# A change to a kernel

A Trainium2 kernel in Tile for eight cores. Each change is traced through the code before it is run; then its result is given, and at the end why.

## The inputs

From the reference program:

~~~python
D_MODEL = 1024
BATCH = 1
SEQ = 256
DEPTH = 2
CTX_LEN = 256
GRID_W = 64
N_MIXERS = 2
N_HGRN = (DEPTH + 1) // 2
N_MAMBA = DEPTH // 2
EPS = 1e-6
HG_HEADS = 8
HG_KDIM = 128
HG_VDIM = D_MODEL // HG_HEADS
HG_KEY = HG_HEADS * HG_KDIM
HG_CHUNK = 16
HG_IN = 3 * HG_KEY + 2 * D_MODEL
HG_SPLITS = [HG_KEY, HG_KEY + D_MODEL, 2 * HG_KEY + D_MODEL, 3 * HG_KEY + D_MODEL]
MB_EXPAND = 2
MB_INNER = MB_EXPAND * D_MODEL
MB_HEADDIM = 64
MB_HEADS = MB_INNER // MB_HEADDIM
MB_GROUPS = 8
MB_HPG = MB_HEADS // MB_GROUPS
MB_STATE = 128
MB_GN = MB_GROUPS * MB_STATE
MB_CONV = 3
MB_CONV_CH = MB_INNER + 2 * MB_GN
MB_CHUNK = 64
MB_IN = MB_INNER + MB_CONV_CH + 2 * MB_HEADS
D_FF = 2816
kernel_name = 'hybrid_hgrn2_mamba2_prefix_dit'
_drawn_inputs = setup_float32
def setup_float32(seed: int = 0) -> dict:
    key = jax.random.key(0)
    ks = jax.random.split(key, 24)
    nrm = lambda k, shape, s: jax.random.normal(k, shape, jnp.float32) * s
    D = D_MODEL
    dt0 = jnp.exp(jax.random.uniform(ks[15], (N_MAMBA, 2, MB_HEADS), jnp.float32)
                  * (math.log(0.1) - math.log(0.001)) + math.log(0.001))
    return {
        'x': nrm(ks[0], (BATCH, SEQ, D), 1.0),
        'c': nrm(ks[1], (BATCH, D), 1.0),
        'ctx': nrm(ks[2], (BATCH, CTX_LEN, D), 1.0),
        'c_ctx': nrm(ks[3], (D,), 1.0),
        'ada_w': nrm(ks[4], (DEPTH, D, 6 * D), D ** -0.5),
        'ada_b': nrm(ks[5], (DEPTH, 6 * D), 0.02),
        'pre_norm': 1.0 + nrm(ks[6], (DEPTH, 2, D), 0.05),
        'post_norm': 1.0 + nrm(ks[7], (DEPTH, 2, D), 0.05),
        'hg_w_in': nrm(ks[8], (N_HGRN, D, HG_IN), D ** -0.5),
        'hg_w_out': nrm(ks[9], (N_HGRN, D, D), D ** -0.5),
        'hg_norm': 1.0 + nrm(ks[10], (N_HGRN, D), 0.05),
        'hg_lb_logits': nrm(ks[11], (2, N_HGRN + 1, HG_KEY), 0.5),
        'mb_w_in': nrm(ks[12], (N_MAMBA, D, MB_IN), D ** -0.5),
        'mb_conv_w': nrm(ks[13], (N_MAMBA, MB_CONV, MB_CONV_CH), MB_CONV ** -0.5),
        'mb_conv_b': nrm(ks[14], (N_MAMBA, MB_CONV_CH), 0.02),
        'mb_dt_bias': dt0 + jnp.log(-jnp.expm1(-dt0)),
        'mb_a_log': jnp.log(jax.random.uniform(ks[16], (N_MAMBA, 2, MB_HEADS), jnp.float32, 1.0, 16.0)),
        'mb_d': 1.0 + nrm(ks[17], (N_MAMBA, MB_HEADS), 0.1),
        'mb_norm': 1.0 + nrm(ks[18], (N_MAMBA, MB_INNER), 0.05),
        'mb_w_out': nrm(ks[19], (N_MAMBA, MB_INNER, D), MB_INNER ** -0.5),
        'ffn_w_up': nrm(ks[20], (DEPTH, D, 2 * D_FF), D ** -0.5),
        'ffn_conv_w': nrm(ks[21], (DEPTH, 3, 3, D_FF), 1.0 / 3.0),
        'ffn_conv_b': nrm(ks[22], (DEPTH, D_FF), 0.02),
        'ffn_w_down': nrm(ks[23], (DEPTH, D_FF, D), D_FF ** -0.5),
    }
def setup_float32(seed=0):
    import zlib
    import numpy as np
    out = dict(_drawn_inputs(seed))
    spreads = {}
    factors = {'mb_conv_b': 6.017, 'mb_d': 19.395, 'ffn_conv_b': 5.205}
    for name, (base, spread) in spreads.items():
        noise = np.random.default_rng([zlib.crc32(name.encode()), seed]).standard_normal(out[name].shape)
        drawn = base * np.exp(spread * noise) if base else spread * noise
        out[name] = jnp.asarray(drawn.astype(out[name].dtype))
    for name, factor in factors.items():
        out[name] = (out[name] * factor).astype(out[name].dtype)
    return out
def setup_inputs():
    return {k: jnp.asarray(v).astype(jnp.bfloat16) for k, v in setup_float32(0).items()}
~~~

## The kernel

This version passes the check below. Parts that the changes do not touch are left out, as marked.

~~~python
import ml_dtypes
import numpy as np
import concourse.bass as bass
from concourse import mybir
BF = mybir.dt.bfloat16
F32 = mybir.dt.float32
U8 = mybir.dt.uint8
AF = mybir.ActivationFunctionType
OP = mybir.AluOpType
ALL = ("core_a", "core_b", "hbm")
EPS = 1e-6
GROUPS = [list(range(8))]
def input_shard_spec():
    return {
        "c": (None, ALL),
        "c_ctx": (ALL,),
        "ada_w": (None, ALL, None),
        "hg_norm": (None, ALL),
        "hg_lb_logits": (None, None, ALL),
        "ffn_conv_w": (None, None, None, ALL),
        "ffn_conv_b": (None, ALL),
        "mb_norm": (None, ALL),
        "mb_d": (None, ALL),
        "mb_dt_bias": (None, None, ALL),
        "mb_a_log": (None, None, ALL),
    }
def _constants():
# ... lines 28 to 69 left out
def kernel(tc, ins, outs):
    from contextlib import ExitStack
    E = mybir.EngineType
    with ExitStack() as ctx:
        ctx.enter_context(tc.manual_schedule(engines={E.Activation, E.Pool, E.SP, E.PE, E.DVE}))
        _kernel(ctx, tc, ins, outs)
def _kernel(ctx, tc, ins, outs):
    from contextlib import ExitStack
    nc = tc.nc
    V, S, PE, G, SY = nc.vector, nc.scalar, nc.tensor, nc.gpsimd, nc.sync
# ... lines 80 to 82 left out
    def new_phase(name):
        phase[0].close()
        phase[0] = ExitStack()
        phase[1] = phase[0].enter_context(tc.sbuf_pool(name=name, bufs=1, reuse_waits="tile"))
    pp = ctx.enter_context(tc.psum_pool(name="pp", bufs=8))
    ncount = [0]
    def W(shape, dt, tag, name=None):
        ncount[0] += 1
        return wp.tile(shape, dt, name=name or f"{tag}_{ncount[0]}", tag=tag)
    def A(shape, dt, tag, bufs=None):
        ncount[0] += 1
        return phase[1].tile(shape, dt, name=f"{tag}_{ncount[0]}", tag=tag, bufs=bufs)
    def P(name, dt=F32, shape=None):
        ncount[0] += 1
        return pp.tile(shape or ([128, 512] if dt == F32 else [128, 1024]), dt, name=f"ps_{name}_{ncount[0]}", tag="ps")
    def mm(out, lhsT, rhs, start=True, stop=True, skip=False):
        return PE.matmul(out, lhsT=lhsT, rhs=rhs, start=start, stop=stop, skip_group_check=skip)
    def bc(apv, n):
        return apv.unsqueeze(len(apv.shape)).to_broadcast([*apv.shape, n])
    new_phase("phA")
    T_EXP, T_SILU, T_SIG = "natural_log_exp_and_others", "silu_and_others", "sigmoid_and_others"
# ... lines 104 to 115 left out
    K = lambda n: cst[:, off[n][0]:off[n][0] + off[n][1]]
# ... lines 117 to 121 left out
    hgw = W([128, 8, 5, 128], BF, "w12")
    hgs = ins["hg_w_in"][0].rearrange("(k p) (s h c) -> s p k h c", p=128, s=5, h=8)
    xown = A([64, 1024], BF, "xown")
    msk = W([128, 256], U8, "msk")
    hd = W([128, 20], BF, "hd")
    S.dma_start(out=pc1[:, 0:1], in_=ins["c"].rearrange("o p -> p o"))
    SY.dma_start(out=adaw[:, 0, 0:2048], in_=ins["ada_w"][0, :, 0:2048])
    SY.dma_start(out=cst[:, 0:256], in_=cbf_d[:, 0:256])
    S.dma_start(out=pc1[:, 1:2], in_=ins["c_ctx"].rearrange("(p o) -> p o", o=1))
    SY.dma_start(out=xnat[:, 2:4, :], in_=ins["ctx"][0].rearrange("(i p) c -> p i c", p=128))
    SY.dma_start(out=xnat[:, 0:2, :], in_=ins["x"][0].rearrange("(i p) c -> p i c", p=128))
    S.preload_act_table_set(T_SILU)
    G.dma_start(out=p1[32:128, :], in_=row(ins["ada_b"][:]))
    G.dma_start(out=p1[0:32, :], in_=row(ins["pre_norm"][:]))
    G.dma_start(out=p2[0:1, :], in_=ins["hg_norm"][:, :])
    G.dma_start(out=p2[1:5, :], in_=ins["hg_lb_logits"].rearrange("d i c -> (d i) c"))
    G.dma_start(out=p2[65:97, :], in_=row(ins["post_norm"][:]))
    pid = SY.partition_id()
    def load_hgw(si):
        SY.dma_start(out=hgw[:, :, si, :], in_=hgs[si][:, :, bass.ds(pid, 1), :].rearrange("p k h c -> p k (h c)"))
    V.memset(scr[:, 2], 0.0)
    att = A([128, 2, 4, 128], BF, "att")
# ... lines 144 to 151 left out
    V.memset(epst[:, 1:2], 1.0)
    upv = ins["ffn_w_up"].rearrange("l (k p) (h c) -> l h p k c", p=128, h=2)
    dnv = ins["ffn_w_down"].rearrange("l (r c) n -> l r c n", r=8)
    mbv = ins["mb_w_in"][0].rearrange("(k p) c -> p k c", p=128)
    mbov = ins["mb_w_out"][0].rearrange("(r p) c -> p r c", p=128)
    def pace(after):
        SY.dma_start(out=pcs[:, 0:after.shape[-1]], in_=after)
    def load_up(l, up, h):
        SY.dma_start(out=up[:, :, h, :], in_=upv[l, h][:, :, bass.ds(pid * 352, 352)])
    def load_da(da, l, mt, a, b):
        SY.dma_start(out=da[:, mt, a:b], in_=dnv[l, a:b, mt * 128:mt * 128 + 128, :].rearrange("r p n -> p r n"))
    def load_db(db, l, a, b):
        SY.dma_start(out=db[:, a:b], in_=dnv[l, a:b, 256:352, :].rearrange("r p n -> p r n"))
    def load_mbw(mbw, o, n, src):
        SY.dma_start(out=mbw[:, :, o:o + n], in_=mbv[:, :, bass.ds(src, n)])
    MA = 32
    MC = (0, MA, 96, 192)
    modp = [W([128, 8, b - a], F32, f"modp{a}") for a, b in zip(MC, MC[1:])]
    mods = W([128, 192], F32, "mods")
    NPX = ((0, 1), (1, 3), (3, 5), (5, 8))
# ... lines 172 to 175 left out
    def hpk(st, k):
        i = next(i for i, (a, b) in enumerate(NPX) if a <= k < b)
        return hps[st][i][:, :, k - NPX[i][0], :]
# ... lines 179 to 187 left out
    def gather(dst, src, pat="R p f -> S p R f"):
        sem = sems.pop()
        i = cc.remote_dma_broadcast_einops(dst, src, remote_sem=sem, repeat=pat)
        cc.wait_inc(sem, i, acquire=[dst])
    def a2a(dst, src, pat="R p S f -> S p R f"):
        sem = sems.pop()
        i = cc.remote_dma_broadcast_einops(dst, src, remote_sem=sem, rearrange=pat)
        cc.wait_inc(sem, i, acquire=[dst])
    def warm(n, cols=512):
        pw = P("warm")
        for _ in range(n):
            mm(pw[:, 0:cols], zer[:], cst[:, 0:cols])
# ... lines 200 to 203 left out
    def ada(part):
        c0, c1 = MC[part:part + 2]
        pa = P("ada")
        for j in range(c0 // 2, c1 // 2):
            o = j * 2 - c0
            mm(pa[:, o:o + 2], adaw[:, j // 48, (j % 48) * 128:(j % 48) * 128 + 128], sct[:])
        return pa
    def ada_take(part, pa):
        c0, c1 = MC[part:part + 2]
        if part == 0:
            tp1 = P("tp1", BF)
            PE.transpose(tp1[:, 0:128], p1[:, :], ident)
            V.tensor_copy(p1T[:], tp1[:, 0:128])
        mo = A([128, c1 - c0], F32, f"mo{part}")
        V.scalar_tensor_tensor(mo[:].rearrange("p (j s) -> p j s", s=2), bc(p1T[:, 32 + c0 // 2:32 + c1 // 2], 2), 0.125,
                               pa[:, 0:c1 - c0].rearrange("p (j s) -> p j s", s=2), OP.mult, OP.add)
        return mo
    def ada_sum(part):
        V.tensor_reduce(mods[:, MC[part]:MC[part + 1]], modp[part][:].rearrange("p r c -> p c r"),
                        mybir.AxisListType.X, OP.add)
# ... lines 224 to 241 left out
    SY.dma_start(out=msk[:], in_=cmask_d[:])
    load_hgw(1)
    SY.dma_start(out=xown[0:32, :], in_=ins["x"][0, bass.ds(pid * 32, 32), :])
    SY.dma_start(out=xown[32:64, :], in_=ins["ctx"][0, bass.ds(pid * 32, 32), :])
    load_hgw(4)
    def load_fconv(mt):
        w = wd3[mt]
        SY.dma_start(out=p2[5 + mt * 18:5 + mt * 18 + 18, 0:w],
                     in_=ins["ffn_conv_w"][:, :, :, mt * 128:mt * 128 + w].rearrange("l a b c -> (l a b) c"))
        SY.dma_start(out=p2[59 + mt * 2:61 + mt * 2, 0:w], in_=ins["ffn_conv_b"][:, mt * 128:mt * 128 + w])
    load_fconv(0)
    SY.dma_start(out=cst[:, 256:], in_=cbf_d[:, 256:])
    load_fconv(1)
    SY.dma_start(out=adaw[:, 0, 2048:], in_=ins["ada_w"][0, :, 2048:])
    load_fconv(2)
    mbdt = W([128, 8, 2, 32], BF, "mbdt")
    mcw, mcb = ins["mb_conv_w"][0], ins["mb_conv_b"]
    SY.dma_start(out=adaw[:, 1], in_=ins["ada_w"][1])
    hgo = W([128, 8, 1024], BF, "w16")
    SY.dma_start(out=hgo[:], in_=ins["hg_w_out"][0].rearrange("(r p) c -> p r c", p=128))
    up0 = W([128, 8, 2, 352], BF, "up")
    load_up(0, up0, 0)
# ... lines 264 to 269 left out
    def fold(l, i):
        V.scalar_tensor_tensor(am[l][i][:], modv[l][:, 3 * i + 1], 1.0, bc(pre[:, l, i], 2), OP.add, OP.mult)
    def fold_more(l, i):
        V.tensor_tensor(gm[l][i][:], modv[l][:, 3 * i + 2], bc(post[:, l, i], 2), OP.mult)
        if (l, i) != (0, 0):
            V.tensor_copy(shb[l][i][:], sh(l, i))
# ... lines 276 to 290 left out
    def fproj(d, k):
        mm(fps[d][:], hgw[:, k, 2 + d, :], hT[:, k, :], k == 0, k == 7)
# ... lines 293 to 319 left out
    def proj(p_, si, ks):
        for k in ks:
            mm(p_[:], hgw[:, k, si, :], hT[:, k, :], k == 0, k == 7)
# ... lines 323 to 338 left out
    def kgate(d):
        V.tensor_scalar(kT[:, d], sg[:, d], lbt[:, 4 + d:5 + d], lbt[:, 2 + d:3 + d], OP.mult, OP.add)
# ... lines 341 to 343 left out
    def vproj(tiles):
        for i in tiles:
            for k in range(8):
                mm(vp[:, i * 128:i * 128 + 128], hT[:, k, i * 128:i * 128 + 128], hgw[:, k, 1, :], k == 0, k == 7)
    lfT = A([128, 2, 4, 128], BF, "lfT")
    def lf_t(d):
        tpl = P("lfT", BF)
        for i in range(4):
            PE.transpose(tpl[:, i * 128:i * 128 + 128], lf[:, d, i * 128:i * 128 + 128], ident)
        V.tensor_copy(lfT[:, d].rearrange("p i t -> p (i t)"), tpl[:, 0:512])
# ... lines 354 to 361 left out
    EX = A([128, 2, 4, 16], F32, "EX")
    EXb = A([128, 2, 4, 16], BF, "EXb")
    EP = [A([128, 512], BF, f"EP{d}") for d in range(2)]
    EN = [A([128, 512], BF, f"EN{d}") for d in range(2)]
    KB = scr[:, 2].rearrange("p (d i j s) -> p d i j s", d=2, i=4, j=4)
# ... lines 367 to 370 left out
    def blocks(d, o, n):
        v = KB[:, d].rearrange("p i j s -> p i (j s)")[:, :, o:o + (n - 1) * 160 + 32]
        return bass.AP(v.tensor, v.offset, [list(v.ap[0]), list(v.ap[1]), [160, n], [1, 32]])
    def decayed(eng, d, dl, c0):
        n = 4 - dl
        sc_ = bc(EXb[:, d, :, c0:c0 + n], 32)
        if d == 0:
            eng.tensor_tensor(blocks(d, dl * 128, n), blocks(d, 0, n), sc_, OP.mult)
        else:
            eng.tensor_tensor(blocks(d, dl * 32, n), blocks(d, dl * 160, n), sc_, OP.mult)
    def khT_(d):
        tpk = P("khT", BF)
        for i in range(4):
            PE.transpose(tpk[:, i * 128:i * 128 + 128], kh[:, d, i * 128:i * 128 + 128], ident)
        S.copy(khT[:, d].rearrange("p i t -> p (i t)"), tpk[:, 0:512])
    for d in range(2):
# ... lines 387 to 400 left out
        V.tensor_tensor(kh[:, d].rearrange("p (i j s) -> p i j s", i=4, j=4), blocks(d, 0, 4),
                        bc(EXb[:, d, :, 10:14], 32), OP.mult)
        decayed(G, d, 3, 5)
        decayed(G, d, 2, 3)
# ... lines 405 to 407 left out
    for d in range(2):
        V.tensor_tensor(qc[:, d].rearrange("p i j s -> p (i j s)"), qs[:], EP[d][:], OP.mult)
        G.tensor_tensor(qh[:, d], qc[:, d], bc(EXb[:, d, :, 6:10], 32), OP.mult)
        decayed(V, d, 1, 0)
    gp = P("g")
# ... lines 413 to 453 left out
    for d in range(2):
        V.copy_predicated(att[:, d], msk[:, d * 128:d * 128 + 128].unsqueeze(1).to_broadcast([128, 4, 128]),
                          pts[d][:].rearrange("p (i t) -> p i t", i=4))
        V.scalar_tensor_tensor(s3[d][:], s2f[d][:], EX[:, d, scan[d][2], 14:15], pus[d][:, 256:384], OP.mult, OP.add)
# ... lines 458 to 496 left out
    load_up(0, up0, 1)
    load_da(da0, 0, 1, 0, 6)
    warm(6)
    HD = 6
    def out_tiles(name, tok):
        t = [P(name) for _ in range(2)]
        at = lambda d: t[d >= HD][:, (d - (d >= HD) * HD) * tok:(d - (d >= HD) * HD) * tok + tok]
        views = [(x[:, 0:(b - a) * tok].rearrange("p (d t) -> p d t", t=tok), a, b)
                 for x, a, b in zip(t, (0, HD), (HD, 8))]
        return at, views
    at, py = out_tiles("y", 64)
    for d in range(8):
        for r in range(8):
            mm(at(d), hgo[:, r, d * 128:d * 128 + 128], rg[:, r, :], r == 0, r == 7)
    idb = lambda n: ident.unsqueeze(1).to_broadcast([128, n, 128])
    def dgo(mt, t):
        return t if mt == 1 else (9 + t if mt == 2 else 15 + t)
    def conv_diag(l, part, dgf):
        for mt, t0, t1 in (((1, 0, 9), (2, 3, 6) if l == 0 else (2, 0, 9)), ((0, 3, 6),))[part]:
            b0, o = 5 + mt * 18 + l * 9, dgo(mt, t0)
            G.tensor_tensor(dgf[:, o:o + t1 - t0], idb(t1 - t0), bc(p2T[:, b0 + t0:b0 + t1], 128), OP.mult)
        return dgf
    def rstd_of(src, nd, tok, scale, tag, dt=F32):
        pm = P("ms")
        for d in range(nd):
            mm(pm[:, 0:tok], ones, src[:, d, :], d == 0, d == nd - 1)
        r_ = A([128, tok], F32, tag, bufs=2)
        r = r_ if dt == F32 else A([128, tok], dt, tag + "b", bufs=2)
        S.activation(r_[:], pm[:, 0:tok], AF.Ln, bias=epst[:, 0:1], scale=scale)
        S.activation(r[:], r_[:], AF.Exp, scale=-0.5)
        return r
    sent = {}
    def post_norm(views, tok, ns, gmv):
        v4 = lambda t: t.rearrange("p d (s t) -> p d s t", s=ns)
        sq = A([128, 8, tok], BF, f"nsq{tok}")
        p1_ = A([128, 8, tok], BF, f"np{tok}")
        for yv, a, b in views:
            S.activation(sq[:, a:b], yv, AF.Square)
            V.tensor_tensor(v4(p1_[:, a:b]), v4(yv), bc(gmv[:, a:b, 0:ns], tok // ns), OP.mult)
        return p1_, rstd_of(sq, 8, tok, 1.0 / 1024, "r1", BF)
    def norm_stage(views, tok, ns, gmv, amv, st, fill=None):
        n2 = tok // ns
        v4 = lambda t: t.rearrange("p d (s t) -> p d s t", s=ns)
        warm(1)
        p1_, r = post_norm(views, tok, ns, gmv)
        if fill:
            warm(2)
            fill[0]()
        warm(5 if fill else 8)
        sq2 = A([128, 8, tok], BF, f"nsq2{tok}")
        p2_ = A([128, 8, tok], F32, f"npb{tok}")
        parts = ((V, 0, 3), (V, 3, 6), (G, 6, 8))
        for eng, a, b in parts:
            eng.tensor_tensor(p1_[:, a:b], p1_[:, a:b], r[:].unsqueeze(1).to_broadcast([128, b - a, tok]), OP.mult)
        for eng, a, b in parts:
            eng.tensor_tensor(xres[:, a:b, 0:tok], xres[:, a:b, 0:tok], p1_[:, a:b], OP.add)
        V.tensor_tensor(sq2[:, 3:6], xres[:, 3:6, 0:tok], xres[:, 3:6, 0:tok], OP.mult)
        for a, b in ((0, 3), (6, 8)):
            S.activation(sq2[:, a:b], xres[:, a:b, 0:tok], AF.Square)
        for eng, a, b in parts:
            eng.tensor_tensor(v4(p2_[:, a:b]), v4(xres[:, a:b, 0:tok]), bc(amv[:, a:b, 0:ns], n2), OP.mult)
        r2 = rstd_of(sq2, 8, tok, 1.0 / 1024, "r2")
        if len(fill or ()) > 2:
            fill[2]()
        warm(9)
        for i, (a, b) in enumerate(NPX):
            hsend = A([128, b - a, tok], BF, f"hs{tok}{i}")
            V.tensor_tensor(hsend[:], p2_[:, a:b], r2[:].unsqueeze(1).to_broadcast([128, b - a, tok]), OP.mult)
            sent["h"] = hsend[0:1, b - a - 1, 0:32]
            gather(hps[st][i][:].rearrange("p r d t -> p r (d t)"), hsend[:].rearrange("p d t -> p (d t)"))
        return fill[1]() if fill else None
    def up_bias(l, up):
        box = []
        def gemv():
            pb = P("ub")
            for h in range(2):
                for mt in range(3):
                    w, c = wd3[mt], (h * 3 + mt) * 2
                    for k in range(8):
                        mm(pb[0:w, c:c + 2], up[:, k, h, mt * 128:mt * 128 + w], shb[l][1][:, k, :], k == 0, k == 7)
            box.append(pb)
        def take():
            pb = box[0]
            ub = W([128, 6, 2], F32, "ub")
            h2 = lambda t: t.rearrange("p (h c) -> p h c", h=2)
            ubf = ub[:].rearrange("p c s -> p (c s)")
            V.tensor_copy(h2(ubf)[:, :, 0:4], h2(pb[:, 0:12])[:, :, 0:4])
            V.tensor_copy(h2(ubf)[0:96, :, 4:6], h2(pb[0:96, 0:12])[:, :, 4:6])
            return ub
        return gemv, take
    def ffn(l, up, dn, st, dgf, ub):
        S.preload_act_table_set(T_SILU)
        ns = 2 if l == 0 else 1
        tok = 32 * ns
        N = 8 * tok
        hv = lambda k: hpk(st, k).rearrange("p r (s t) -> p s r t", s=ns)
        vw = lambda ps: ps[:, 0:N].rearrange("p (s r t) -> p s r t", s=ns, r=8)
        pa = [P("a") for _ in range(3)]
        for k in range(8):
            for mt in range(3):
                w = wd3[mt]
                mm(vw(pa[mt])[0:w], up[:, k, 0, mt * 128:mt * 128 + w], hv(k), k == 0, k == 7)
        for mt in range(3):
            w = wd3[mt]
            S.activation(apx[mt][0:w, 1:5, 1:65], pa[mt][0:w, 0:256].rearrange("p (a b) -> p a b", a=4), AF.Identity,
                         bias=ub[0:w, mt, 0:1])
            if ns == 2:
                S.activation(apc[mt][0:w, 1:257], pa[mt][0:w, 256:512], AF.Identity, bias=ub[0:w, mt, 1:2])
        da, db = dn
        order = (1, 0, 2) if ns == 2 else (1, 2, 0)
        accs = {}
        def tap(eng, mt, t):
            w = wd3[mt]
            if t == 0:
                accs[mt] = A([128, 256], F32, f"acc{mt}")
            src = apx[mt][0:w, t // 3:t // 3 + 4, t % 3:t % 3 + 64]
            b = 5 + mt * 18 + l * 9 + t
            o, wt = accs[mt][0:w].rearrange("p (a b) -> p a b", a=4), p2T[0:w, b:b + 1]
            if t == 0:
                eng.tensor_scalar(o, src, wt, None, OP.mult)
            else:
                eng.scalar_tensor_tensor(o, src, wt, o, OP.mult, OP.add)
        if ns == 2:
            seq = [(0, 0), (0, 1), (0, 2)] + [x for t in range(6) for x in ((0, t + 3), (2, t))] + [(2, t) for t in (6, 7, 8)]
            cuts = (0, 11, 16, 18)
        else:
            seq = [(0, t) for t in range(9)]
            cuts = (0, 6, 9, 9)
        def taps(n):
            for mt, t in seq[cuts[n]:cuts[n + 1]]:
                tap(V, mt, t)
        taps(0)
        pvs, pcs_ = {}, {}
        def vproj_(mt):
            w = wd3[mt]
            pvs[mt] = P("v")
            for k in range(8):
                mm(vw(pvs[mt])[0:w], up[:, k, 1, mt * 128:mt * 128 + w], hv(k), k == 0, k == 7)
        def conv(mt):
            w = wd3[mt]
            if mt or ns == 2:
                pcs_[mt] = P("cv")
            if mt == 1 or (mt == 2 and ns == 1):
                for t in range(9):
                    mm(pcs_[mt][0:w, 0:256].rearrange("p (a b) -> p a b", a=4), dgf[0:w, dgo(mt, t), 0:w],
                       apx[mt][0:w, t // 3:t // 3 + 4, t % 3:t % 3 + 64], t == 0, t == 8)
            if ns == 2:
                for t in range(3):
                    mm(pcs_[mt][0:w, 256:512], dgf[0:w, dgo(mt, 3 + t), 0:w], apc[mt][0:w, t:t + 256], t == 0, t == 2)
        def send(mt):
            w = wd3[mt]
            sv = A([128, 512], F32, "sv", bufs=2)
            cb_ = p2T[0:w, 59 + mt * 2 + l:60 + mt * 2 + l]
            if mt in accs:
                S.activation(sv[0:w, 0:256], accs[mt][0:w], AF.Silu, bias=cb_)
                if ns == 2:
                    S.activation(sv[0:w, 256:512], pcs_[mt][0:w, 256:512], AF.Silu, bias=cb_)
            else:
                S.activation(sv[0:w, 0:N], pcs_[mt][0:w, 0:N], AF.Silu, bias=cb_)
            snd = A([w, 8, tok], BF, f"snd{mt}{tok}")
            for s in range(ns):
                V.scalar_tensor_tensor(snd[:, :, s * 32:s * 32 + 32], vw(pvs[mt])[0:w, s], ub[0:w, 3 + mt, s:s + 1],
                                       vw(sv)[0:w, s], OP.add, OP.mult)
            sent["f"] = snd[0:1, 7, 0:32]
            a2a(rf[l][mt][:], snd[:])
        a, b, c = order
        vproj_(a)
        conv(a)
        conv(b)
        vproj_(b)
        conv(c)
        vproj_(c)
        send(a)
        if l == 0:
            pace(sent["f"])
            load_db(db, 0, 3, 6)
        taps(1)
        send(b)
        if l == 0:
            pace(sent["f"])
            load_db(db, 0, 6, 8)
        taps(2)
        send(c)
        S.preload_act_table_set(T_EXP)
        at, py = out_tiles("yf", tok)
        for yv, d0, d1 in py:
            mm(yv, zer[:], cst[:, 0:(d1 - d0) * tok], True, False, True)
        for mt in order:
            last = mt == order[2]
            for r, d in [(r, d) for d in range(8) for r in range(8)] if last else [(r, d) for r in range(8) for d in range(8)]:
                wt = da[:, mt, r, d * 128:d * 128 + 128] if mt < 2 else db[:, r, d * 128:d * 128 + 128]
                mm(at(d), wt, rf[l][mt][:, r, :], False, last and r == 7, True)
        return py
    dgf0 = conv_diag(0, 0, W([128, 21, 128], BF, "dgf"))
    new_phase("phB")
    ub0 = norm_stage(py, 64, 2, gm[0][0], am[0][1], 0, up_bias(0, up0))
    conv_diag(0, 1, dgf0)
    ada_sum(2)
    for i in range(2):
        fold(1, i)
        fold_more(1, i)
    pace(sent["h"])
    load_da(da0, 0, 1, 6, 8)
    load_da(da0, 0, 0, 0, 4)
    load_da(da0, 0, 0, 4, 8)
    db0 = W([96, 8, 1024], BF, "w16")
    load_db(db0, 0, 0, 3)
    mbw = W([128, 8, 768], BF, "w12")
    p3T = W([128, 18], F32, "p3T")
    dgm = W([128, 4, 3, 128], BF, "dgm")
    wdt = W([128, 8, 8], BF, "wdt")
    dI = W([128, 4, 128], BF, "dI")
    mb = W([128, 6, 2], F32, "mb")
    pidv = V.partition_id()
    py = ffn(0, up0, (da0, db0), 0, dgf0, ub0)
    pace(sent["f"])
    SY.dma_start(out=mbdt[:], in_=mbv[:, :, 6144:6208].rearrange("p k (d h) -> p k d h", d=2))
    V.tensor_copy(wdt[:].rearrange("p k (d j) -> p k d j", d=2), mbdt[:, :, :, bass.ds(pidv * 4, 4)])
    load_mbw(mbw, 256, 128, pid * 128 + 4096)
    load_mbw(mbw, 384, 128, pid * 128 + 5120)
    load_mbw(mbw, 0, 256, pid * 256 + 2048)
    SY.dma_start(out=p3[0:6, :], in_=mcw[:, bass.ds(pid * 256, 256)].rearrange("t (a c) -> a t c", a=2))
    SY.dma_start(out=p3[12:14, :], in_=mcb[:, bass.ds(pid * 256, 256)].rearrange("o (a c) -> (o a) c", a=2))
    for ct in range(2, 4):
        o = pid * 128 + ct * 1024
        SY.dma_start(out=p3[ct * 3:ct * 3 + 3, :], in_=mcw[:, bass.ds(o, 128)])
        SY.dma_start(out=p3[12 + ct:13 + ct, :], in_=mcb[:, bass.ds(o, 128)])
    SY.dma_start(out=p3[16:18, :], in_=row(ins["mb_norm"][:]))
    SY.dma_start(out=hd[:, 0:8], in_=ins["mb_dt_bias"].rearrange("o d j -> o (d j)").to_broadcast([128, 8]))
    SY.dma_start(out=hd[:, 8:16], in_=ins["mb_a_log"].rearrange("o d j -> o (d j)").to_broadcast([128, 8]))
    SY.dma_start(out=hd[:, 16:20], in_=ins["mb_d"][:].to_broadcast([128, 4]))
    load_mbw(mbw, 512, 256, pid * 256)
    mbo = W([128, 16, 1024], BF, "mbo")
    def load_mbo(q):
        SY.dma_start(out=mbo[:, 4 * q:4 * q + 4], in_=mbov[:, 4 * q:4 * q + 4])
    box = []
    def mb_gemv():
        pdt = P("dt")
        mm(pdt[:, 0:32], zer[:], cst[:, 0:32], True, False, True)
        for i in range(4):
            for k in range(8):
                mm(pdt[:, i * 8:i * 8 + 8], shb[1][0][:, k, i // 2:i // 2 + 1].to_broadcast([128, 128]), wdt[:, k],
                   False, False, True)
        box.append(pdt)
    def mb_gemv2():
        pb = P("mb")
        for ct in range(4):
            for k in range(8):
                mm(pb[:, ct * 2:ct * 2 + 2], mbw[:, k, ct * 128:ct * 128 + 128], shb[1][0][:, k, :], k == 0, k == 7)
        tp3 = P("tp3", BF)
        PE.transpose(tp3[:, 0:18], p3[:, :], ident[0:18, 0:18])
        box.extend((pb, tp3))
    def mb_take():
        V.tensor_copy(p3T[:], box[2][:, 0:18])
        V.tensor_copy(mb[:, 0:4].rearrange("p c s -> p (c s)"), box[1][:, 0:8])
    norm_stage(py, 64, 2, gm[0][1], am[1][0], 1, (mb_gemv, mb_take, mb_gemv2))
    G.tensor_tensor(dgm[:].rearrange("p a b c -> p (a b) c"), idb(12), bc(p3T[:, 0:12], 128), OP.mult)
    G.tensor_tensor(dI[:], idb(4), bc(hd[:, 16:20], 128), OP.mult)
    dgf1 = conv_diag(1, 0, W([128, 21, 128], BF, "dgf"))
    new_phase("phC")
    pace(sent["h"])
    for q in range(4):
        load_mbo(q)
    up1 = W([128, 8, 2, 352], BF, "up")
    for h in range(2):
        load_up(1, up1, h)
    da1 = W([128, 2, 8, 1024], BF, "big32")
    for a in (0, 4):
        load_da(da1, 1, 1, a, a + 4)
    load_da(da1, 1, 0, 0, 2)
    hv = lambda k: hpk(1, k).rearrange("p r (s t) -> p s r t", s=2)
    pdt = box[0]
    pps = {ct: P("mp") for ct in (2, 3)}
    def mproj(ct, ks=range(8)):
        n, ns = (512, 2) if ct < 3 else (256, 1)
        for k in ks:
            mm(pps[ct][:, 0:n].rearrange("p (s r t) -> p s r t", s=ns, r=8), mbw[:, k, ct * 128:ct * 128 + 128],
               hv(k)[:, 0:ns], k == 0, k == 7)
    hc = [A([128, 2, 2, 256], BF, f"hc{i}") for i in range(4)]
    for k in range(8):
        if k % 2 == 0:
            for kk in range(2):
                V.tensor_copy(hc[k // 2][:, kk].rearrange("p s (r t) -> p s r t", r=8), hv(k + kk))
        for i in range(4):
            mm(pdt[:, i * 8:i * 8 + 8], hc[k // 2][:, k % 2, i // 2, (i % 2) * 128:(i % 2) * 128 + 128], wdt[:, k],
               False, k == 7, True)
        if k % 2:
            mproj(2, (k - 1, k))
            mproj(3, (k - 1, k))
    def mpad(eng, ct):
        for s in range(2 if ct < 3 else 1):
            o, x_, b_ = mpd[ct][:, s, 1:257], pps[ct][:, s * 256:s * 256 + 256], mb[:, ct, s:s + 1]
            if eng is S:
                S.activation(o, x_, AF.Identity, bias=b_)
            else:
                V.tensor_scalar(o, x_, b_, None, OP.add)
    cvs = {}
    def mconv(ct):
        n, ns = (512, 2) if ct < 3 else (256, 1)
        pc = P("mc")
        for t in range(3):
            mm(pc[:, 0:n].rearrange("p (s t) -> p s t", s=ns), dgm[:, ct, t, :], mpd[ct][:, 0:ns, t:t + 256], t == 0, t == 2)
        cv = A([128, 512], BF, f"cv{ct}")
        cvs[ct] = (cv, pc, n)
    def msilu(ct):
        cv, pc, n = cvs[ct]
        S.activation(cv[:, 0:n], pc[:, 0:n], AF.Silu, bias=p3T[:, 12 + ct:13 + ct])
    dtr = A([128, 4, 8], F32, "dtr")
    dtb = A([128, 4, 8], F32, "dtb")
    dta = A([128, 4, 8], BF, "dta")
    dt = A([128, 4, 8], F32, "dt")
    av = A([128, 8], F32, "av")
    b4 = lambda x: x.unsqueeze(1).to_broadcast([128, 4, 8])
    S.activation(av[:], hd[:, 8:16], AF.Exp)
    V.tensor_tensor(dtr[:], pdt[:, 0:32].rearrange("p (i c) -> p i c", i=4), b4(hd[:, 0:8]), OP.add)
    S.activation(dtb[:], dtr[:], AF.Abs)
    S.activation(dtb[:], dtb[:], AF.Exp, scale=-1.0)
    S.activation(dtb[:], dtb[:], AF.Ln, bias=epst[:, 1:2])
    V.scalar_tensor_tensor(dt[:], dtr[:], 0.0, dtb[:], OP.max, OP.add)
    V.scalar_tensor_tensor(dta[:], dt[:], -1.0, b4(av[:]), OP.mult, OP.mult)
    ldt = A([128, 2, 8], F32, "ldt")
    V.tensor_scalar(ldt[:], dt[:, 0:2], 1e-37, None, OP.max)
    S.activation(ldt[:], ldt[:], AF.Ln)
    mpad(V, 2)
    mpad(V, 3)
    pps[0] = P("mp")
    mproj(0)
    pbz = P("mbz")
    for i in range(2):
        for k in range(8):
            mm(pbz[:, i:i + 1], mbw[:, k, 512 + i * 128:640 + i * 128], shb[1][0][:, k, 0:1], k == 0, k == 7)
    V.tensor_copy(mb[:, 4:6, 0], pbz[:, 0:2])
    psm = P("sm")
    le, ge, sgt, slt = K("f0")[:, 0:128], K("b0")[:, 256:384], K("sgt"), K("slt")
    for d in range(2):
        tri = le if d == 0 else ge
        strict = sgt if d == 0 else slt
        first = d
        o = d * 4
        c = lambda i: dta[:, i, o:o + 4]
        q = lambda n: psm[:, n * 8 + o:n * 8 + o + 4]
        mm(q(first), tri, c(first))
        mm(q(1 - first), ones, c(first), True, False)
        mm(q(1 - first), tri, c(1 - first), False, True)
        mm(q(2 + 1 - first), strict, c(2 + 1 - first))
        mm(q(2 + first), ones, c(2 + 1 - first), True, False)
        mm(q(2 + first), strict, c(2 + first), False, True)
    nacs = A([128, 2, 8], F32, "nacs")
    V.tensor_tensor(nacs[:].rearrange("p i c -> p (i c)"), ldt[:].rearrange("p i c -> p (i c)"), psm[:, 0:16], OP.subtract)
    wf = A([128, 2, 8], BF, "wf")
    wfe = A([128, 16], F32, "wfe")
    S.activation(wfe[:], psm[:, 16:32], AF.Exp)
    Wt, Cd, pes = {}, {}, {}
    for jp in range(2):
        for d in range(2):
            e = A([128, 2, 384], BF, f"Wt{jp}{d}")
            ec = A([128, 2, 256], BF, f"Cd{jp}{d}")
            for jj in range(2):
                Wt[2 * jp + jj, d], Cd[2 * jp + jj, d] = e[:, jj], ec[:, jj]
            pes[jp, d] = (e, ec)
    col = lambda i, c: dta[:, i, c:c + 1].to_broadcast([128, 128])
    f0, b0 = K("f0"), K("b0")
    def clamped_sums(d):
        pe_ = P("ac")
        for jj in range(2):
            c, o = d * 4 + jj, jj * 256
            mm(pe_[:, o:o + 256], col(d, c), (b0 if d else f0)[:, 128:384], True, False, True)
            h = o if d else o + 128
            mm(pe_[:, h:h + 128], col(1 - d, c), ge if d else le, False, True, True)
        S.activation(pes[0, d][1][:].rearrange("p j t -> p (j t)"), pe_[:], AF.Exp)
        X = A([128, 2, 384], F32, "X", bufs=2)
        for jj in range(2):
            c, o = d * 4 + jj, jj * 256
            for i, x0, t0, w in (((0, 0, 0, 128), (1, 128, 0, 256)) if d else ((0, 0, 0, 256), (1, 256, 128, 128))):
                V.tensor_scalar(X[:, jj, x0:x0 + w], pe_[:, o + t0:o + t0 + w], nacs[:, i, c:c + 1], ldt[:, i, c:c + 1],
                                OP.add, OP.min)
        return X
    def masked(j, d):
        c = d * 4 + j
        pe_ = P("ac")
        mm(pe_[:], col(d, c), b0 if d else f0, True, False, True)
        if d:
            mm(pe_[:, 0:256], col(0, c), b0[:, 256:512], False, False, True)
        else:
            mm(pe_[:, 256:512], col(1, c), f0[:, 0:256], False, False, True)
        for b in (0, 2):
            mm(pe_[:, b * 128:b * 128 + 128], ident, K("negb") if d else K("negf"), False, True, True)
        bl = pe_[:].rearrange("p (b t) -> p b t", b=4)
        e = Wt[j, d].rearrange("p (b t) -> p b t", b=3)
        for o, x_, i in ((e[:, 0], bl[:, 0], 0), (e[:, 1:3], bl[:, 1:3], 1)) if d else ((e[:, 0:2], bl[:, 0:4:3], 0),
                                                                                     (e[:, 2], bl[:, 2], 1)):
            S.activation(o, x_, AF.Exp, bias=nacs[:, i, c:c + 1])
        S.activation(Cd[j, d].rearrange("p (b t) -> p b t", b=2), bl[:, 1:4:2], AF.Exp)
    X0 = clamped_sums(0)
    X1 = clamped_sums(1)
    mpad(V, 0)
    V.tensor_tensor(wf[:].rearrange("p i c -> p (i c)"), wfe[:], dt[:, 2:4].rearrange("p i c -> p (i c)"), OP.mult)
    masked(2, 0)
    mconv(2)
    masked(2, 1)
    mconv(3)
    S.activation(pes[0, 0][0][:], X0[:], AF.Exp)
    masked(3, 0)
    S.activation(pes[0, 1][0][:], X1[:], AF.Exp)
    masked(3, 1)
    S.preload_act_table_set(T_SILU)
    pps[1] = P("mp")
    mproj(1)
    mpad(V, 1)
    mconv(0)
    msilu(2)
    msilu(3)
    msilu(0)
    Bt, Ct = cvs[2][0], cvs[3][0]
    zp = P("z")
    def zproj(i):
        for k in range(8):
            mm(zp[:, i * 256:i * 256 + 256].rearrange("p (r t) -> p r t", r=8), mbw[:, k, 512 + i * 128:640 + i * 128],
               hv(k)[:, 0], k == 0, k == 7)
    zproj(0)
    mconv(1)
    msilu(1)
    pcb = P("cb")
    mm(pcb[:, 0:256], Bt[:, 0:128], Ct[:, 0:256])
    mm(pcb[:, 256:512], Bt[:, 128:256], Ct[:, 0:256])
    zproj(1)
    def wmul(j, d):
        V.tensor_tensor(Wt[j, d], Wt[j, d], cbm[d][:].rearrange("p i t -> p (i t)"), OP.mult)
    def cmul(eng, j, d):
        eng.tensor_tensor(Cd[j, d], Cd[j, d], Ct[:, 0:256], OP.mult)
    jd = [(j, d) for j in range(4) for d in range(2)]
    for j, d in jd:
        cmul(V if d == 0 else G, j, d)
    cbm = [A([128, 3, 128], BF, f"cbm{d}") for d in range(2)]
    pcv = pcb[:].rearrange("p (b t) -> p b t", b=4)
    for d in range(2):
        V.tensor_tensor(cbm[d][:, 0:3:2], pcv[:, 0:4:3], (ge if d else le).unsqueeze(1).to_broadcast([128, 2, 128]), OP.mult)
        V.tensor_copy(cbm[d][:, 1], pcv[:, 1 + d])
    tpb = P("bT", BF)
    for i in range(2):
        PE.transpose(tpb[:, i * 128:i * 128 + 128], Bt[:, 256 + i * 128:256 + i * 128 + 128], ident)
    Bc = A([128, 2, 128], BF, "Bc")
    S.copy(Bc[:].rearrange("p i c -> p (i c)"), tpb[:, 0:256])
    zs = A([128, 2, 256], BF, "zs")
    for j in range(2):
        for d in range(2):
            wmul(j, d)
    xs = A([128, 2, 2, 256], BF, "hc0")[:].rearrange("p a s c -> p (a s) c")
    tpx2 = [P("xsT", BF) for _ in range(2)]
    for h in (1, 0):
        for c_ in range(2):
            for i in (2 * h, 2 * h + 1):
                PE.transpose(tpx2[h][:, (i % 2) * 256 + c_ * 128:(i % 2) * 256 + c_ * 128 + 128],
                             cvs[c_][0][:, i * 128:i * 128 + 128], ident)
    for i in range(2):
        S.activation(zs[:, i], zp[:, i * 256:i * 256 + 256], AF.Silu, bias=mb[:, 4 + i, 0:1])
    S.preload_act_table_set(T_EXP)
    xsw = [A([128, 2, 4, 64], BF, f"xsw{d}") for d in range(2)]
    for h in (1, 0):
        V.tensor_copy(xs[:, 2 * h:2 * h + 2].rearrange("p i c -> p (i c)"), tpx2[h][:, 0:512])
        if h:
            for d in range(2):
                (V, G)[d].tensor_tensor(xsw[d][:], xs[:, 2:4].rearrange("p i (j c) -> p i j c", j=4),
                                        bc(wf[:, :, d * 4:d * 4 + 4], 64), OP.mult)
    for j in (2, 3):
        for d in range(2):
            wmul(j, d)
    warm(6)
    pst = P("st")
    for d in range(2):
        for i in range(2):
            mm(pst[:, d * 256:d * 256 + 256], Bc[:, i, :], xsw[d][:, i].rearrange("p j c -> p (j c)"), i == 0, i == 1)
    Sd = A([128, 2, 256], BF, "Sd")
    S.copy(Sd[:].rearrange("p d c -> p (d c)"), pst[:])
    yz = A([128, 2, 384], F32, "X", bufs=2)[:, :, 0:256]
    ysq = A([128, 2, 256], BF, "ysq")
    for i in range(2):
        pyt = P("yt")
        for j in (2 * i, 2 * i + 1):
            o0 = (j % 2) * 64
            o = pyt[o0:o0 + 64, 0:256]
            t0, t1 = pyt[o0:o0 + 64, 0:128], pyt[o0:o0 + 64, 128:256]
            xj = lambda s_: xs[:, s_, j * 64:j * 64 + 64]
            mm(o, xj(0), Wt[j, 0][:, 0:256], True, False, True)
            mm(o, xj(1), Wt[j, 1][:, 128:384], False, False, True)
            mm(t1, xj(1), Wt[j, 0][:, 256:384], False, False, True)
            mm(t0, xj(0), Wt[j, 1][:, 0:128], False, False, True)
            mm(t0, xj(0), dI[:, j], False, False, True)
            mm(t1, xj(1), dI[:, j], False, False, True)
            for d in range(2):
                mm(o, Sd[:, d, j * 64:j * 64 + 64], Cd[j, d], False, d == 1, True)
        V.tensor_tensor(yz[:, i], pyt[:, 0:256], zs[:, i], OP.mult)
        S.activation(ysq[:, i], yz[:, i], AF.Square)
    ry = rstd_of(ysq, 2, 256, 1.0 / 256, "ry")
    sm_ = A([128, 8, 2, 32], BF, "sm_")
    for i in range(2):
        V.scalar_tensor_tensor(sm_[:, :, i, :], yz[:, i].rearrange("p (r t) -> p r t", r=8), p3T[:, 16 + i:17 + i],
                               ry[:].rearrange("p (r t) -> p r t", r=8), OP.mult, OP.mult)
    a2a(rm[:].rearrange("p r i t -> p r (i t)"), sm_[:].rearrange("p r i t -> p r (i t)"))
    pace(sm_[0:1, 7, 1, :])
    db1 = W([96, 8, 1024], BF, "w16")
    for q in range(2):
        load_db(db1, 1, 4 * q, 4 * q + 4)
    load_da(da1, 1, 0, 2, 4)
    ubx1 = up_bias(1, up1)
    ubx1[0]()
    ub1 = ubx1[1]()
    warm(8)
    at, py = out_tiles("ym", 32)
    for d in range(8):
        for k in range(16):
            mm(at(d), mbo[:, k, d * 128:d * 128 + 128], rm[:, k // 2, k % 2, :], k == 0, k == 15)
    new_phase("phD")
    norm_stage(py, 32, 1, gm[1][0], am[1][1], 2)
    pace(sent["h"])
    load_da(da1, 1, 0, 4, 8)
    py = ffn(1, up1, (da1, db1), 2, dgf1, ub1)
    p1_, r = post_norm(py, 32, 1, gm[1][1])
    xb = A([128, 8, 32], BF, "xb")
    fs = A([128, 256], BF, "fs")
    ov = outs[0][0].rearrange("(r t) (q c) -> q t r c", r=8, q=4)
    for h in range(2):
        a, b, pq = 4 * h, 4 * h + 4, slice(64 * h, 64 * h + 64)
        V.tensor_tensor(p1_[:, a:b], p1_[:, a:b], r[:].unsqueeze(1).to_broadcast([128, 4, 32]), OP.mult)
        V.tensor_tensor(xb[:, a:b], xres[:, a:b, 0:32], p1_[:, a:b], OP.add)
        pf = P("fin", BF)
        for d in range(a, b):
            q = d // 2
            PE.transpose(pf[q * 32:q * 32 + 32, (d % 2) * 128:(d % 2) * 128 + 128], xb[:, d, :], ident)
        (S.copy if h == 0 else V.tensor_copy)(fs[pq], pf[pq, 0:256])
        gather(rfin[pq], fs[pq])
    for h in range(2):
        for q in (2 * h, 2 * h + 1):
            (SY, S)[q % 2].dma_start(out=ov[q], in_=rfin[q * 32:q * 32 + 32])
~~~

## The check

Each version is built for the chip and then run in the instruction-level simulator with its race detector on. The run must end, and the outputs must be finite and agree with the reference within bounds. A version can fail by a data race, a semaphore race, a deadlock, NaN or inf, wrong values, a read of memory that it has not written, or a refusal by the build. The simulator fills memory that was never written with NaN and refuses most reads of bytes that still belong to an earlier tile. Tile gives a tile its slot at its first write; tiles of one tag take their slots in the order in which the code first writes them, while other ready work may be reordered; a deadlock over slots is found when the kernel is built.

## Change 1, to the kernel above

~~~diff
--- before.py
+++ after.py
@@ -722,10 +722,6 @@
         SY.dma_start(out=p3[ct * 3:ct * 3 + 3, :], in_=mcw[:, bass.ds(o, 128)])
         SY.dma_start(out=p3[12 + ct:13 + ct, :], in_=mcb[:, bass.ds(o, 128)])
     SY.dma_start(out=p3[16:18, :], in_=row(ins["mb_norm"][:]))
-    SY.dma_start(out=hd[:, 0:8], in_=ins["mb_dt_bias"].rearrange("o d j -> o (d j)").to_broadcast([128, 8]))
-    SY.dma_start(out=hd[:, 8:16], in_=ins["mb_a_log"].rearrange("o d j -> o (d j)").to_broadcast([128, 8]))
-    SY.dma_start(out=hd[:, 16:20], in_=ins["mb_d"][:].to_broadcast([128, 4]))
-    load_mbw(mbw, 512, 256, pid * 256)
     mbo = W([128, 16, 1024], BF, "mbo")
     def load_mbo(q):
         SY.dma_start(out=mbo[:, 4 * q:4 * q + 4], in_=mbov[:, 4 * q:4 * q + 4])
@@ -755,6 +751,10 @@
     dgf1 = conv_diag(1, 0, W([128, 21, 128], BF, "dgf"))
     new_phase("phC")
     pace(sent["h"])
+    SY.dma_start(out=hd[:, 0:8], in_=ins["mb_dt_bias"].rearrange("o d j -> o (d j)").to_broadcast([128, 8]))
+    SY.dma_start(out=hd[:, 8:16], in_=ins["mb_a_log"].rearrange("o d j -> o (d j)").to_broadcast([128, 8]))
+    SY.dma_start(out=hd[:, 16:20], in_=ins["mb_d"][:].to_broadcast([128, 4]))
+    load_mbw(mbw, 512, 256, pid * 256)
     for q in range(4):
         load_mbo(q)
     up1 = W([128, 8, 2, 352], BF, "up")
@@ -763,7 +763,6 @@
     da1 = W([128, 2, 8, 1024], BF, "big32")
     for a in (0, 4):
         load_da(da1, 1, 1, a, a + 4)
-    load_da(da1, 1, 0, 0, 2)
     hv = lambda k: hpk(1, k).rearrange("p r (s t) -> p s r t", s=2)
     pdt = box[0]
     pps = {ct: P("mp") for ct in (2, 3)}
@@ -997,7 +996,7 @@
     db1 = W([96, 8, 1024], BF, "w16")
     for q in range(2):
         load_db(db1, 1, 4 * q, 4 * q + 4)
-    load_da(da1, 1, 0, 2, 4)
+    load_da(da1, 1, 0, 0, 3)
     ubx1 = up_bias(1, up1)
     ubx1[0]()
     ub1 = ubx1[1]()
@@ -1009,7 +1008,7 @@
     new_phase("phD")
     norm_stage(py, 32, 1, gm[1][0], am[1][1], 2)
     pace(sent["h"])
-    load_da(da1, 1, 0, 4, 8)
+    load_da(da1, 1, 0, 3, 8)
     py = ffn(1, up1, (da1, db1), 2, dgf1, ub1)
     p1_, r = post_norm(py, 32, 1, gm[1][1])
     xb = A([128, 8, 32], BF, "xb")
~~~

### Trace

1. The diff, in order.
 - Hunk 1 removes four SY DMAs after the `p3[16:18]` load: `hd[:, 0:8]`, `hd[:, 8:16]`, `hd[:, 16:20]` and `load_mbw(mbw, 512, 256, pid * 256)`, which fills `mbw` columns 512:768.
 - Hunk 2 puts the same four after `new_phase("phC")` and `pace(sent["h"])`, ahead of the `load_mbo` loop.
 - Hunk 3 removes `load_da(da1, 1, 0, 0, 2)`.
 - Hunk 4 changes rows 2:4 of `da1[:, 0]` to rows 0:3.
 - Hunk 5 changes rows 4:8 to 3:8.
 - No semaphore, PSUM bank, pool tag or tile shape changes. `hd` is `W([128, 20], BF, "hd")`.

2. Hunks 3 to 5: are all rows of `da1[:, 0]` still written once, before use? The old pieces were 0:2, 2:4 and 4:8; the new ones are 0:3 and 3:8, together 0 to 7. `load_da` takes `dnv[l, a:b, 0:128, :]` as "r p n -> p r n", so source and destination have 3 rows and then 5, with matching shapes. The first reader is `da[:, mt, r, d * 128:d * 128 + 128]` with mt = 0 inside `ffn(1, ...)`, written after `load_da(da1, 1, 0, 3, 8)`. The slot of `da1` is still taken by `load_da(da1, 1, 1, 0, 4)`, its first write, at an unchanged place. Closed.

3. `mbw` columns 512:768: who reads them, and where?
 - `mb_gemv2` reads `ct * 128:ct * 128 + 128` for ct = 0..3: 0:128, a middle trip 256:384, and last 384:512. It stops below 512.
 - `mproj` has ct in 0..3, so it also ends at 512.
 - `pbz` reads `512 + i * 128:640 + i * 128`, that is 512:640 and 640:768, after phC begins.
 - `zproj` reads the same ranges later.
 Both readers of 512:768 follow the moved load in the code. The tile got its slot earlier, from `load_mbw(mbw, 256, 128, ...)`. Closed by the `pbz` loop standing below the phC loads.

4. Can the moved SY DMAs form a cycle behind `pace(sent["h"])`? That pace reads the last `hsend` of the second `norm_stage`. Its production needs `p1_`, `r2`, `mb_gemv` and `mb_gemv2`. `mb_gemv` reads `wdt`, fed by `mbdt`, whose load stays early; `mb_gemv2` reads `mbw[0:512]` and `p3`, whose loads stay in place. None of the moved bytes feeds `hsend`, so no cycle arises there.

5. `hd` columns 0:16: the readers are `S.activation(av[:], hd[:, 8:16], AF.Exp)` and the add with `b4(hd[:, 0:8])`. Both stand after phC's `hc` loop, below the moved loads, so these columns are written first.

6. `hd` columns 16:20: which instruction reads them first? The code between the second `norm_stage` and `new_phase("phC")` has
 `G.tensor_tensor(dI[:], idb(4), bc(hd[:, 16:20], 128), OP.mult)`.
 The only printed writer of those columns is
 `SY.dma_start(out=hd[:, 16:20], in_=ins["mb_d"][:].to_broadcast([128, 4]))`,
 which now stands after `new_phase("phC")`. Before the change it stood ahead of `norm_stage`, and the read followed it. Now the read comes first in the traced order, so it has no earlier write to depend on. The later DMA becomes a write after a read: it waits for GpSimd, not the reverse.

7. Could another write cover `hd` earlier? Among the printed lines, `hd` appears only at its creation, the three moved DMAs, and the readers in steps 5 and 6. Several short ranges are left out, including lines 144 to 151 beside memsets; a fill there is not visible and is not assumed. Even a zero fill would leave `dI` without `mb_d`, and the skip term `mm(t0, xj(0), dI[:, j], ...)` would lose its factor, so the version would fail as wrong values.

8. What does the early read meet? The tile takes its slot at its first write, and all printed writes come later. The GpSimd multiply therefore reads bytes that no instruction has written: the simulator's NaN fill or bytes of no valid owner. If NaN were carried on, it would enter `dI` and then `pyt` for all four heads, on to `yz` and the output. The unwritten read comes before that. The neighbouring `dgm` multiply on GpSimd reads `p3T[:, 0:12]`, written in `mb_take`, and is unaffected.

9. Weighing: the `da1` split and the `mbw` move close. The `hd[:, 16:20]` read is moved ahead of its sole visible writer, and this holds on every schedule, since the dependency now runs from read to write. The forecast is a failure by a read of memory never written, at the `dI` multiply. Less likely labels are NaN further on, or a build refusal of a tile read before its first write.

Verdict before the run: it reads memory that it has not written, or goes out of bounds (chance of passing: 3 in 100).

### Result

The version read memory that it had not written, or went out of bounds.

~~~text
concourse.bass_interp.WorkerFailure: Worker process crashed during simulation: 1 (exit code 1), 2 (exit code 1), 3 (exit code 1), 4 (exit code 1), 5 (exit code 1), 6 (exit code 1), 7 (exit code 1), 8 (exit code 1)
Worker 1 raised RuntimeError: Attempt to read data for sbuf tensor hd_12_117 (id: 17) accessed memory that's uninitialized
(The other workers' errors are in this exception's `raised`, and on stderr.)
~~~

## Trying a fix

Steps 6 and 8 found this fault: the message's uninitialized sbuf tensor `hd_12_117` on worker 1 is `hd`, read through `hd[:, 16:20]` by the `dI` multiply. Moving that multiply below its moved load supplies the order and keeps all four loads deferred.

~~~diff
--- before.py
+++ after.py
@@ -748,5 +748,4 @@
     norm_stage(py, 64, 2, gm[0][1], am[1][0], 1, (mb_gemv, mb_take, mb_gemv2))
     G.tensor_tensor(dgm[:].rearrange("p a b c -> p (a b) c"), idb(12), bc(p3T[:, 0:12], 128), OP.mult)
-    G.tensor_tensor(dI[:], idb(4), bc(hd[:, 16:20], 128), OP.mult)
     dgf1 = conv_diag(1, 0, W([128, 21, 128], BF, "dgf"))
     new_phase("phC")
@@ -755,4 +754,5 @@
     SY.dma_start(out=hd[:, 8:16], in_=ins["mb_a_log"].rearrange("o d j -> o (d j)").to_broadcast([128, 8]))
     SY.dma_start(out=hd[:, 16:20], in_=ins["mb_d"][:].to_broadcast([128, 4]))
+    G.tensor_tensor(dI[:], idb(4), bc(hd[:, 16:20], 128), OP.mult)
     load_mbw(mbw, 512, 256, pid * 256)
     for q in range(4):
~~~

The multiply now follows the write of columns 16:20 and depends on it, while `dI` is first read much later, in the `pyt` loop. The new risk is that GpSimd waits behind `pace(sent["h"])`; that pace needs only `hsend`, whose GpSimd parts come earlier, so no cycle appears. `dI` keeps its own tag and no space total changes. The columns 0:16 and the `mbw` readers already follow their loads, so a hidden second fault is unlikely. Chance of passing: 93 in 100.

The patched version passed the check.

The run confirms that the order of load, multiply and read of `dI` suffices in the simulator; the patched version was not run on a chip. The patch cures the fault and keeps the whole change. It gives up building `dI` before phC's pace and loads. The `mb_d` load alone could instead return above `norm_stage`. The run tested the `da1` split and the `mbw` move only together.

## Why change 1 failed

In straight code a read takes no data dependency on a write traced after it; the rule comes from the code's order, and the message agrees. Before the change, the `mb_d` load stood above `norm_stage`, so the multiply had a write to wait for. The same order would hold on a chip (not run): GpSimd would scale the identity by whatever SBUF held, so nothing would make the `mb_d` term right.

The trace in hindsight. Step 6 decided it, by setting the `dI` multiply against the moved `mb_d` load. Step 8 named the symptom that the message reports. The recounts hold: rows 0:3 and 3:8 cover all 8; `mb_gemv2` and `mproj` end at column 512; `pbz` reads 512:640 and 640:768. One sentence of step 4 is false: the last `hsend` does not need `mb_gemv` or `mb_gemv2`. It is made from `p2_` and `r2`; `mb_gemv` only stands ahead of `r2`'s matmuls in TensorE's queue, and `mb_gemv2`, as `fill[2]()`, is issued after them. The step's conclusion, that no cycle arises, is untouched.

Step 7 left open a fill of `hd` in left-out lines; the message rules out one that covers the bytes read. The patched version keeps the moved loads and the new `da1` split, and it passed, so the conclusions of steps 2 to 5 are borne out in the simulator. The trace named no second fault, and the run showed none.

To carry over. When a change moves a tile's loads later in a Tile kernel, list every reader of each column range, and check that none is left above its new writer, small constant builds on GpSimd included.
